# A change to a kernel

A Trainium2 kernel in Tile. Each change is traced through the code before it is run; then its result is given, and at the end why.

## The inputs

From the reference program:

~~~python
D_MODEL = 1024
BATCH = 1
SEQ = 256
DEPTH = 1
CHUNK = 64
EPS = 1e-6
GLA_HEADS = 4
GLA_DK = 128
GLA_DV = 128
GLA_LOWRANK = 16
GLA_TAU = 16.0
GLA_QK = GLA_HEADS * GLA_DK
GLA_V = GLA_HEADS * GLA_DV
SGU_GROUPS = 4
SGU_GROUP_DIM = 128
SGU_BLOCK = 128
SGU_W = SGU_GROUPS * SGU_GROUP_DIM
PEER_HEADS = 8
PEER_DKEY = 256
PEER_NKEYS = 128
PEER_TOPK = 16
PEER_EXPERTS = PEER_NKEYS * PEER_NKEYS
PEER_TOKEN_BLOCK = 128
IN_COLS = (GLA_QK, GLA_QK, GLA_V, GLA_V, GLA_LOWRANK, SGU_W, SGU_W, D_MODEL, D_MODEL)
IN_WIDTH = sum(IN_COLS)
GRID_W = 64
CTX_LEN = 256
RET_HEADS = 4
RET_DK = 256
RET_DV = 512
RET_CHUNK = 128
FOURIER_GROUPS = 4
FOURIER_DG = 256
D_FF = 2816
ROPE_BASE = 10000.0
N_MOD = 9
RET_QK = RET_HEADS * RET_DK
RET_V = RET_HEADS * RET_DV
FOURIER_W = FOURIER_GROUPS * FOURIER_DG
IN_COLS_2 = 2 * RET_QK + 2 * RET_V + FOURIER_W + 2 * D_MODEL
_drawn_inputs = setup_inputs
def setup_inputs(seed=0):
    out = dict(first_inputs(seed))
    for name, value in second_inputs(seed + 1).items():
        if name != "x":
            out[name + "_2"] = value
    return out
def setup_inputs(seed=0):
    import zlib
    import numpy as np
    out = dict(_drawn_inputs(seed))
    spreads = {}
    factors = {'gla_norm_g': 3.865,
     'sgu_ln_g': 6.014,
     'sgu_ln_b': 6.093,
     'sgu_b': 3.85,
     'final_g': 2.771,
     'c_ctx_2': 3.789,
     'b_ada_2': 3.154,
     'norm_ffn1_2': 8.0,
     'norm_mix_2': 8.0,
     'ret_gn_w_2': 25.823,
     'norm_ffn2_2': 31.095,
     'norm_final_2': 8.103}
    for name, (base, spread) in spreads.items():
        noise = np.random.default_rng([zlib.crc32(name.encode()), seed]).standard_normal(out[name].shape)
        drawn = base * np.exp(spread * noise) if base else spread * noise
        out[name] = __import__('jax').numpy.asarray(drawn.astype(out[name].dtype))
    for name, factor in factors.items():
        out[name] = (out[name] * factor).astype(out[name].dtype)
    return out
~~~

## The kernel

This version passes the check below. Parts that the changes do not touch are left out, as marked.

~~~python
from contextlib import ExitStack
import numpy as np
import concourse.bacc as _bacc
import concourse.bass as bass
import concourse.tile as _tile
from concourse import mybir
from concourse._compat import with_exitstack
from concourse.bass_utils import run_bass_kernel_spmd as _run
F32 = mybir.dt.float32
F32R = mybir.dt.float32r
F16 = mybir.dt.float16
U16 = mybir.dt.uint16
# ... lines 13 to 16 left out
P = 128
T = 256
D = 1024
KD = D // P
EPS = 1e-6
NEG = -3.0e38
NFF = 22
# ... lines 24 to 41 left out
        self.nc, self.raw, self.split = nc, raw, split
        self.ahead_raw, self.ahead_split = ahead_raw, ahead_split
        self.row, self.ahead_row, self.row_end = None, 0, 0
        self.late, self.soon = [], []
    def later(self, fn, n=0):
        self.late.append([n, fn])
# ... lines 48 to 50 left out
        fs, self.soon = self.soon, []
# ... lines 52 to 63 left out
    def run(self, items, begin=None):
# ... lines 65 to 89 left out
        for kind, ap, fn in items:
# ... lines 91 to 119 left out
def merge(main, fill, first=0, every=1.0):
    out, k, acc = [], 0, 0.0
    n = 0
    for it in main:
# ... lines 124 to 135 left out
def over(a, at, last, b):
    at = {n: list(x) for n, x in at.items()}
    total, done = sum(c for c, _ in b), 0.0
# ... lines 139 to 142 left out
    for i, it in enumerate(a):
# ... lines 144 to 148 left out
    for i, it in enumerate(a):
# ... lines 150 to 156 left out
def body(ctx, tc, I, out):
    nc = tc.nc
    act, dve, pe, pool = nc.scalar, nc.vector, nc.tensor, nc.gpsimd
    const = ctx.enter_context(tc.tile_pool(name="const", bufs=1))
# ... lines 161 to 166 left out
    em = Emit(nc, rawp, splp, RAW, 3)
    def bankA():
        return psA.tile([P, 512], F32, name="acc", tag="acc")
    def bankB():
        return psB.tile([P, 512], F32, name="wk", tag="wk")
# ... lines 172 to 176 left out
    def table(func):
        act.activation(out=dummy, in_=one, func=func)
    vec = const.tile([P, NVEC], F32, name="vec")
    modx = const.tile([P, 72], F32, name="modx")
# ... lines 181 to 194 left out
    NSCR = {"pa": 6, "pb": 3, "pd": 4}
    def scr(wk, shape=(P, 512)):
        return wk.tile(list(shape), F32, name="scr", tag="scr", bufs=NSCR[wk.name])
    def ones_sum(qs, bank=bankB):
        ps = bank()
# ... lines 200 to 212 left out
    def parts(x, gain, y, wk, ready=None, pairs=range(4)):
# ... lines 214 to 225 left out
        def squares():
            for p in pairs:
                qs.append(scr(wk))
                act.activation(out=qs[-1], in_=x[:, 2 * p:2 * p + 2, :].rearrange("p a t -> p (a t)"), func=AF.Square)
        return his, lows, squares, qs
    def parts_of(x, gain, y, wk, ready, then=None):
        his, lows, squares, qs = parts(x, gain, y, wk, ready)
        his()
        lows()
        em.later(lambda: (table(AF.Sqrt), squares()))
        if then is not None:
            em.later(then)
        return qs
    def mm3s(ps, sp, xh, xl, width):
        for k in ORDER:
            sl = slice(k * P, k * P + P)
            for (hi, lo), o in zip(sp, ps):
                pe.matmul(o, hi[:, sl], xh[:, k, :width], start=k == ORDER[0], stop=False)
                pe.matmul(o, lo[:, sl], xh[:, k, :width], start=False, stop=False)
        for k in ORDER:
            sl = slice(k * P, k * P + P)
            for (hi, lo), o in zip(sp, ps):
                pe.matmul(o, hi[:, sl], xl[:, k, :width], start=False, stop=k == ORDER[-1])
    def late_norm(x, r, gain, n, of, when, shift=None, lag=1):
        def f(d):
            hi, lo = n()
            t = of(d)
            dve.scalar_tensor_tensor(out=t, in0=x[:, d, :], scalar=gain[:, d:d + 1], in1=r, op0=ALU.mult, op1=ALU.mult)
            if shift is None:
                em.later(lambda: act.copy(hi[:, d, :], t))
                em.later(lambda: dve.tensor_tensor(out=lo[:, d, :], in0=t, in1=hi[:, d, :], op=ALU.subtract), lag)
                return
            sh = shift[:, d:d + 1]
            em.later(lambda: act.activation(out=hi[:, d, :], in_=t, func=AF.Identity, bias=sh))
            em.later(lambda: dve.scalar_tensor_tensor(out=lo[:, d, :], in0=t, scalar=sh, in1=hi[:, d, :],
                                                      op0=ALU.add, op1=ALU.subtract), lag)
        for d in range(KD):
            if when is None:
                f(d)
            else:
                em.later(lambda d=d: f(d), when[d])
    def shift_parts(c0, y):
        sh = modx[:, c0:c0 + 8].unsqueeze(2).to_broadcast([P, KD, 2])
        act.copy(y[0][:, :, T:T + 2], sh)
        dve.tensor_tensor(out=y[1][:, :, T:T + 2], in0=sh, in1=y[0][:, :, T:T + 2], op=ALU.subtract)
    def root(ps, scale=1.0 / D, bias=None):
        r = npool.tile([P, T], F32, name="rr", tag="rr", bufs=1)
        act.activation(out=r, in_=ps[:, :T], func=AF.Sqrt, bias=(eps if bias is None else bias)[:, 0:1], scale=scale)
        return r
    def unit_y(ap, y, evac, bank, width=T + 2):
        def fn(hi, lo):
            ps = bank()
            chunks(ps[:, :width], hi, lo, y(), width, ORDER)
            em.later(lambda: evac(ps))
        return ("w", ap, fn)
    def shifted(ps, wk):
        c = wk.tile([P, 1], F32, name="dc", tag="dc", bufs=4)
        dve.tensor_copy(c, ps[:, T:T + 1])
        return c
    def npair(pl, tag, width=T):
        full = T + 2 if pl is npool else T
        hi = pl.tile([P, KD, full], F32R, name=tag + "hi", tag=tag + "hi")
        lo = pl.tile([P, KD, full], F32R, name=tag + "lo", tag=tag + "lo")
        return hi[:, :, :width], lo[:, :, :width]
    def apair():
        return [npool.tile([P, T], F32R, name=n, tag=n, bufs=2) for n in ("ah", "al")]
    def split(src, hi, lo):
        act.copy(hi, src)
        dve.tensor_tensor(out=lo, in0=src, in1=hi, op=ALU.subtract)
# ... lines 295 to 297 left out
    def chunks(o, hi, lo, x, width, order=range(KD)):
        xh, xl = x
        for k in order:
            sl = slice(k * P, k * P + P)
            mm3(o, hi[:, sl], lo[:, sl], xh[:, k, :width], xl[:, k, :width], k == order[0], k == order[-1])
    def fm(ap, x, evac, bank=bankB):
        def fn(hi, lo):
            ps = bank()
            chunks(ps[:, :T], hi, lo, x(), T)
            em.later(lambda: evac(ps))
        return ("w", ap, fn)
    def tm(aps, xs, evac, bank):
        box = {}
        items = []
        for u in range(4):
            def fn(hi, lo, u=u):
                if u == 0:
                    box["ps"] = [[bank() for _ in range(2)] for _ in xs]
                for kk in range(2):
                    k = 2 * u + kk
                    sl = slice(kk * 512, kk * 512 + 512)
                    for i, x in enumerate(xs):
                        xh, xl = x()
                        for t in range(2):
                            ts = slice(t * P, t * P + P)
                            o = box["ps"][i][t]
                            pe.matmul(o, xh[:, k, ts], hi[:, sl], start=k == 0, stop=False)
                            pe.matmul(o, xh[:, k, ts], lo[:, sl], start=False, stop=False)
                            pe.matmul(o, xl[:, k, ts], hi[:, sl], start=False, stop=k == KD - 1)
                if u == 3:
                    for i in range(len(xs)):
                        for t in range(2):
                            em.later(lambda i=i, t=t: evac(i, t, box["ps"][i][t]))
            items.append(("w", aps[u], fn))
        return items
    class Acc:
        def __init__(self, bank=bankA):
            self.b, self.bank = None, bank
        def step(self, hi, lo, xh, xl, first, last):
            if first:
                self.b = [self.bank() for _ in range(4)]
            for d in range(KD):
                sl = slice(d * P, d * P + P)
                o = self.b[d // 2][:, (d % 2) * T:(d % 2) * T + T]
                mm3(o, hi[:, sl], lo[:, sl], xh, xl, first and d % 2 == 0, last and d % 2 == 1)
        def o(self, d):
            return self.b[d // 2][:, (d % 2) * T:(d % 2) * T + T]
    def gate_y(pa_, pb_, wk):
        ca, cb = shifted(pa_, wk), shifted(pb_, wk)
        s = wk.tile([P, T], F32, name="xs", tag="xs", bufs=2)
        u = E_["p"].tile([P, T], F32, name="nn", tag="nn", bufs=3)
        dve.tensor_tensor(out=s, in0=pa_[:, :T], in1=E_["r"], op=ALU.mult)
        dve.tensor_tensor(out=u, in0=pb_[:, :T], in1=E_["r"], op=ALU.mult)
        def silu():
            act.activation(out=s, in_=s, func=AF.Silu, bias=ca)
# ... lines 353 to 418 stand in the diff
        def gate_c(j):
            ps = hold.pop(("c", j))
# ... lines 421 to 487 stand in the diff
    A = ExitStack()
    pa = A.enter_context(tc.tile_pool(name="pa", bufs=1))
    hst = A.enter_context(tc.tile_pool(name="hst0", bufs=1))
    x0 = hst.tile([P, KD, T], F32, name="x0")
    nc.sync.dma_start(out=x0[:, 0:4, :], in_=I["x"][:, 0:4, :])
    act.dma_start(out=vec, in_=I["vec"])
    ones = const.tile([P, P], F32, name="ones")
    dve.memset(ones, 1.0)
    warm = bankB()
# ... lines 497 to 499 left out
    def load_cs(queue, *ns):
        for n in ns or range(2):
            queue.dma_start(out=K["cs"][n], in_=I["cc"][n].partition_broadcast(P))
    def silu_cs():
        for n in range(2):
            act.activation(out=K["cs"][n], in_=K["cs"][n], func=AF.Silu)
# ... lines 506 to 531 left out
    pool.dma_start(out=wgu, in_=I["wgu"])
# ... lines 533 to 535 left out
    def load_rest():
        for nm in rows:
            nc.sync.dma_start(out=rows[nm], in_=I[nm].partition_broadcast(P))
        nc.sync.dma_start(out=wsT, in_=I["wsT"])
        for n in range(2):
            nc.sync.dma_start(out=kT[n], in_=I[("k1", "k2")[n]])
    n1 = npair(npool, "n")
    def begin(fetch):
        his, lows, squares, S["q"] = parts(x0, V("norm1_g"), Y1(), pa)
        em.ahead_raw, em.ahead_split = 1, 0
        fetch()
        nc.sync.dma_start(out=x0[:, 4:8, :], in_=I["x"][:, 4:8, :])
        em.ahead_raw = RAW
# ... lines 549 to 554 left out
        em.ahead_split = 3
        em.later(lambda: (squares(), qsum(S["q"])))
        em.later(norm1, 2)
    def norm1():
        S["r"] = root(ones_sum(S["q"][:1], bankA))
        dve.reciprocal(out=S["r"], in_=S["r"])
        late_norm(x0, S["r"], V("norm1_g"), lambda: n1, lambda d: scr(pa)[:, :T], [0, 0, 1, 1, 2, 2, 3, 3])
# ... lines 562 to 564 left out
    pool.dma_start(out=dr, in_=I["decay"].partition_broadcast(P))
    lg = const.tile([P, 8], F32, name="lg")
    def mask_w():
# ... lines 568 to 584 left out
    def ev_tm(dst):
        def f(i, t, ps):
            act.copy(dst[:, t, :], ps)
# ... lines 588 to 595 left out
    def ev_r(j):
        def f(ps):
            dve.tensor_tensor(out=silr[:, j, :], in0=ps[:, :T], in1=S["r"], op=ALU.mult)
            em.later(lambda: act.activation(out=silr[:, j, :], in_=silr[:, j, :], func=AF.Silu))
# ... lines 600 to 610 left out
    def gla_z():
        b = [bankB() for _ in range(2)]
# ... lines 613 to 633 left out
    def gla_k(t):
        def f():
            ps = bankB()
            pe.matmul(ps, maskL, la[:, t, :], start=True, stop=True)
            def g():
                e = scr(pa)
                act.activation(out=e, in_=ps, func=AF.Exp)
                dve.tensor_tensor(out=ktm[:, t, :], in0=e, in1=ktm[:, t, :], op=ALU.mult)
            em.later(g)
        return ("e", None, f)
    def gla_dec():
        ps = bankB()
# ... lines 646 to 650 left out
    def gla_kv(c):
# ... lines 652 to 669 left out
    def gla_o(p):
        def f():
            ps = bankB()
            for hh in range(2):
                h = 2 * p + hh
                for c in range(4):
                    pe.matmul(ps[:, hh * T + c * 64:hh * T + c * 64 + 64], S["st", c][:, h, :],
                              qT[:, h, c * 64:c * 64 + 64], start=True, stop=True)
            o = pa.tile([P, 2, T], F32, name="go", tag="go", bufs=2)
            sq = scr(pa)
            def g():
                act.copy(o.rearrange("p a t -> p (a t)"), ps)
                act.activation(out=sq, in_=ps, func=AF.Square)
            em.later(g)
            S["go", p] = (o, sq)
        return ("e", None, f)
    def gla_n():
        ps = bankB()
# ... lines 688 to 699 left out
    def gla_r(p):
        def f():
            dg = scr(pa, (P, 4, P))
            for n in range(4):
                dve.tensor_scalar(out=dg[:, n, :], in0=ident, scalar1=S["gr"][:, 4 * p + n:4 * p + n + 1], scalar2=None,
                                  op0=ALU.mult)
            def g():
                S["gb", p] = bankA()
                pe.matmul(S["gb", p], ones, dg.rearrange("p n t -> p (n t)"), start=True, stop=True)
            em.later(g, 1)
        return ("e", None, f)
    def gla_y(p):
        def f():
            o, r = S["go", p][0], S["gb", p]
            dve.tensor_tensor(out=o.rearrange("p a t -> p (a t)"), in0=o.rearrange("p a t -> p (a t)"), in1=r,
                              op=ALU.mult)
            for hh in range(2):
                h = 2 * p + hh
                dve.scalar_tensor_tensor(out=o[:, hh, :], in0=o[:, hh, :], scalar=V("gla_norm_g")[:, h:h + 1],
                                         in1=silr[:, h, :], op0=ALU.mult, op1=ALU.mult)
            split(o, ya[0][:, 2 * p:2 * p + 2, :], ya[1][:, 2 * p:2 * p + 2, :])
        return ("e", None, f)
    vn = pa.tile([P, 2, 512], F32, name="vn")
    def sgu_st():
# ... lines 724 to 734 left out
    def sgu_ln(t):
        def f():
            mv, sd = S["mv", t], S["sd", t]
            dve.reciprocal(out=sd[:, 1:2], in_=sd[:, 0:1])
            n = scr(pa)
            dve.scalar_tensor_tensor(out=mv[:, 1:2], in0=mv[:, 0:1], scalar=-1.0, in1=sd[:, 1:2],
                                     op0=ALU.mult, op1=ALU.mult)
            act.activation(out=n, in_=gsv[:, t, :], func=AF.Identity, scale=sd[:, 1:2], bias=mv[:, 1:2])
            dve.tensor_tensor(out=n, in0=n, in1=rows["sgu_ln_g"], op=ALU.mult)
            dve.tensor_tensor(out=vn[:, t, :], in0=n, in1=rows["sgu_ln_b"], op=ALU.add)
        return ("e", None, f)
    def sgu_mix(p):
        def f():
            ps = bankB()
            for gg in range(2):
                g = 2 * p + gg
                for b in range(2):
                    c0 = gg * T + b * P
                    pe.matmul(ps[:, c0:c0 + P], vn[:, b, g * P:g * P + P], wsT[:, g, :], start=True, stop=True)
            def h():
                m = scr(pa, (P, 2, 2, P))
                bs = rows["sgu_b"].rearrange("p (g i) -> p g i", g=4)[:, 2 * p:2 * p + 2, :]
                dve.tensor_tensor(out=m, in0=ps.rearrange("p (g b i) -> p g b i", g=2, b=2),
                                  in1=bs.unsqueeze(2).to_broadcast([P, 2, 2, P]), op=ALU.add)
                y = m.rearrange("p g b i -> p g (b i)")
                dve.tensor_tensor(out=y, in0=y, in1=gsu[:, 2 * p:2 * p + 2, :], op=ALU.mult)
                em.later(lambda: split(y, yb[0][:, 2 * p:2 * p + 2, :], yb[1][:, 2 * p:2 * p + 2, :]))
            em.later(h)
        return ("e", None, f)
    def ev_gelu_tm(i, t, ps):
        act.activation(out=gsv[:, t, :], in_=ps, func=AF.Gelu_apprx_tanh)
    w1 = I["w1"]
    evsu = ev_act(gsu, AF.Gelu_apprx_tanh)
    evga, evgb = ev_act(sga, AF.Tanh, 0.5), ev_act(sgb, AF.Tanh, 0.5)
    def first_unit(hi, lo):
        ps, (yh, yl) = bankA(), Y1()
        for ks in (ORDER[:4], ORDER[4:]):
            for k in ks:
                for x in (yh, yl):
                    pe.matmul(ps[:, :T], hi[:, k * P:k * P + P], x[:, k, :], start=x is yh and k == ORDER[0], stop=False)
# ... lines 775 to 778 left out
    units += [unit_y(w1[9 + j], Y1, lambda ps, j=j: em.later(lambda: ev_q(j)(ps), 2 - j) if j < 3 else ev_q(j)(ps),
                     bankA if j < 3 else bankB, T) for j in range(1, 4)]
    units += [unit_y(w1[4], Y1, ev_alr, bankB, T)]
    units += [unit_y(w1[21 + j], Y1, ev_r(j), bankB, T) for j in range(4)]
    units += tm(w1[0:4], [X1], ev_tm(ktm), bankA) + tm(w1[5:9], [X1], ev_tm(vtm), bankA)
    units += tm(w1[13:17], [X1], ev_gelu_tm, bankA) + [fm(w1[17 + j], X1, evsu(j)) for j in range(4)]
    units += [fm(w1[25 + j], X1, evga(j)) for j in range(8)] + [fm(w1[33 + j], X1, evgb(j)) for j in range(8)]
    mh = pa.tile([P, KD, T], F32R, name="mh")
    ml = pa.tile([P, KD, T], F32R, name="ml")
    def branch(u, y, is_b):
        def fn(hi, lo):
            ps = bankB()
# ... lines 791 to 797 left out
            def g():
# ... lines 799 to 801 left out
                else:
# ... lines 803 to 806 left out
                    em.later(lambda: split_half(t, mh[:, j2, :], ml[:, j2, :]))
            em.later(g)
        return fn
    wb = [("w", I["wb"][u], branch(u, yb, True)) for u in range(4)]
    units += wb + [("w", I["wa"][u], branch(u, ya, False)) for u in range(4)]
    accw = Acc()
    hres = x0
    def wout(k):
        def fn(hi, lo):
            accw.step(hi, lo, mh[:, k, :], ml[:, k, :], k == 0, k == KD - 1)
            if k == KD - 1:
                wdone()
        return fn
# ... lines 820 to 824 left out
    def norm2():
        S["r"] = root(ones_sum(S["q"][:1]))
        table(AF.Gelu_apprx_tanh)
        dve.reciprocal(out=S["r"], in_=S["r"])
        hT["n2"] = npair(npool, "n")
        late_norm(hres, S["r"], V("norm2_g"), X2, lambda d: hres[:, d, :], [0, 0, 0, 0, 0, 1, 1, 1])
    units += [("w", I["wo"][k], wout(k)) for k in range(KD)]
# ... lines 832 to 841 stand in the diff
                dve.tensor_tensor_reduce(out=K["junk"] if w else raw, in0=raw, in1=K["cs"][w], scale=1.0,
                                         scalar=V("b_ada_2")[:, j:j + 1], op0=ALU.mult, op1=ALU.add,
                                         accum_out=dst[:, j:j + 1])
            if j < 40:
                dot(modc, 1)
                em.later(lambda: dot(modx, 0), 1)
            else:
                dot(modx, 0)
        return ("r", I["ada"][j], fn)
    adas = [ada(j) for j in range(72)]
    items = []
    for n, u in enumerate(units):
        items += at.get(n, []) + [u]
        if n in ADA_A:
            items.append(adas[ADA_A.index(n)])
    B = {}
# ... lines 858 to 879 left out
    def ctx_norm(name, c0, x, qs, n):
        st = {}
        def a():
# ... lines 883 to 886 left out
            for j, q in enumerate(st["q"]):
                act.activation(out=q, in_=x()[:, 2 * j:2 * j + 2, :].rearrange("p a t -> p (a t)"), func=AF.Square)
        def b(func):
            st["r"] = root(ones_sum(st["q"][:1]))
            table(func)
            dve.reciprocal(out=st["r"], in_=st["r"])
        def c(when):
            late_norm(x(), st["r"], st["g"], n, lambda d: x()[:, d, :], when, modc[:, c0:c0 + 8], 0)
        return a, lambda: qsum(st["q"]), b, c
    def ev_qc(j):
        def f(ps):
            q = B["p"].tile([P, T], F32, name="qc", tag="qc", bufs=3)
            act.copy(q, ps[:, :T])
            B["qc", j] = q
        return f
    def score(j):
        def f():
            q = B.pop(("qc", j))
            ps = bankA()
            for t in range(2):
                pe.matmul(ps[:, t * P:t * P + P], q[:, t * P:t * P + P], kT[j % 2], start=True, stop=True)
            def g():
                for t in range(2):
                    act.copy(B["s", j % 2, t][:, j // 2, :], ps[:, t * P:t * P + P])
            em.soon.append(g)
        return ("e", None, f)
    def top16(which, width):
        rep = [B["p"].tile([P, width], F32, name=f"rep{width}", tag=f"rep{width}", bufs=2) for _ in which]
# ... lines 915 to 1076 left out
    def q_bank(n):
        if n == len(S["qb"]):
            S["qb"].append(bankA() if n < 4 else bankB())
        return S["qb"][n]
    def first_units(sp):
        ps = [q_bank(n) for n in range(2)]
        mm3s([p[:, :T] for p in ps], sp, *Y1(), T)
        em.later(norm2, 1)
    def early_q(j):
        n, a = [(n, js.index(j)) for n, js in enumerate(QB) if j in js][0]
        return unit_y(I["wq"][j], Y1, lambda ps: None, lambda: q_bank(n)[:, a * T:a * T + T], T)
    NQ = 2 * len(QB)
    items += [("w", list(I["wq"][0:2]), first_units)] + [early_q(j) for j in range(2, NQ - 1)]
# ... lines 1090 to 1092 left out
    for j in range(NQ, 16):
# ... lines 1094 to 1096 left out
        if j > NQ and j % 2 == 0:
            items.append(topk(0, (j - NQ) // 2 - 1))
        items.append(fm(I["wq"][j], X2, ev_qc(j)))
# ... lines 1100 to 1111 left out
    for g in range(T // NG):
        for n, it in enumerate(gbuild(0, g)):
            gb.setdefault(GB0 + g * GB1 // 31 + 2 * n, []).append(it)
    for b in range(2):
        gb[GB0 + GB1 + 3 + b] = [E(lambda b=b: ready(b, B["G", 0][:, b, :]))]
# ... lines 1117 to 1134 left out
    def load_ctx(n):
        pool.dma_start(out=part(40 + 4 * n, 4), in_=I["ctx"][:, 4 * n:4 * n + 4, :])
    def load_rows():
        em.rows(lambda n: flat(part(28 + 4 * (n % 3), 4)), 2, ADA_C)
    accp = Acc()
    def ready(b, a):
        ah, al = apair()
        split(a, ah, al)
        C["a", b] = (ah, al)
    def ready1(b):
# ... lines 1145 to 1148 left out
        elif n + 8 < 32:
# ... lines 1150 to 1153 left out
    def expert_v(b):
        def fn(hi, lo):
            ah, al = C.pop(("a", b))
            accp.step(hi, lo, ah, al, b == 0, b == P - 1)
            if b == P - 1:
                done_c()
            elif b < 62:
                em.soon.append(lambda: ready(b + 2, B["G", 0][:, b + 2, :]))
            elif b < P - 2:
                em.soon.append(lambda: ready1(b + 2))
        return fn
    E_ = {}
    Ex = ExitStack()
    def open_pd():
        Gx.close()
        Sx.close()
        pd = Ex.enter_context(tc.tile_pool(name="pd", bufs=1))
        E_["p"] = pd
        E_["x"] = pd.tile([P, KD, T], F32, name="x")
        h1 = pd.tile([P, KD, T], F32, name="h1")
        E_["h1"] = h1
        pool.dma_start(out=h1, in_=hD)
# ... lines 1176 to 1190 left out
    def done_c():
        pd, x, h1, fg = E_["p"], E_["x"], E_["h1"], V("final_g")
        def add(d):
            dve.tensor_tensor(out=h1[:, d, :], in0=accp.o(d), in1=h1[:, d, :], op=ALU.add)
        E_["q"] = parts_of(h1, E_["g"], E_["y"], pd, add)
    def rest_c():
        pd, x, h1, qs, fg = E_["p"], E_["x"], E_["h1"], E_["q"], V("final_g")
        ps = bankA()
        for k in range(KD):
            pe.matmul(ps[:, :T], E_["w"][:, k, :], qs[k // 2][:, (k % 2) * T:(k % 2) * T + T], start=k == 0,
                      stop=k == KD - 1)
# ... lines 1202 to 1208 stand in the diff
        def sum_x():
            s1 = ones_sum(qs[:1])
            E_["r1"] = scr(pd)[:, :T]
            act.activation(out=E_["r1"], in_=s1[:, :T], func=AF.Sqrt, bias=eps[:, 0:1], scale=1.0 / D)
            table(AF.Silu)
        def x_c(d):
            dve.scalar_tensor_tensor(out=x[:, d, :], in0=h1[:, d, :], scalar=fg[:, d:d + 1], in1=E_["r1"],
# ... lines 1216 to 1220 left out
        for n, f in enumerate(steps):
            em.later(f, 2 * n + 8)
    def ev(b):
        return ("w", I["pv"][b], expert_v(b))
    first = []
# ... lines 1226 to 1232 stand in the diff
             50: lambda: load_early(5), 52: lambda: load_ctx(0), 54: lambda: load_ctx(1), 55: silu_cs,
             56: lambda: load_early(6), 58: lambda: load_early(7), 60: load_rows}
    for b in range(64):
        if b == 44:
            first.append(E(open_rows))
        first += [ev(b)]
        first += places.get(b, [])
        if b in loads:
            first.append(E(loads[b]))
# ... lines 1242 to 1247 left out
    steps = [[a] for a in adas[n:ADA_C]] + [[("e", None, f)] for f in (
        lambda: (nc_pair(), table(AF.Sqrt), nca()), ncq, lambda: em.later(lambda: ncb(AF.Silu)),
        lambda: em.later(lambda: ncc([0, 1, 2, 3, 4, 5, 6, 7])))]
    items += [("e", None, open_c)] + first + [("e", None, Cgx.close)]
    for i, u in enumerate(second):
        items.append(u)
        if i > 1 and i % 3 == 0 and steps:
            items += steps.pop(0)
    assert not steps
    items += [("e", None, em.flush), ("e", None, open_pd), ev(P - 2), ev(P - 1)]
    def gain_of(pl, name, c0):
        g = pl.tile([P, KD], F32, name="gain", tag="gain", bufs=3)
        dve.scalar_tensor_tensor(out=g, in0=modx[:, c0:c0 + 8], scalar=1.0, in1=V(name), op0=ALU.add, op1=ALU.mult)
        return g
    def half_gate(c0, factor):
        hg = E_["p"].tile([P, KD], F32, name="hg", tag="hg", bufs=2)
        dve.tensor_scalar(out=hg, in0=modx[:, c0:c0 + 8], scalar1=factor, scalar2=None, op0=ALU.mult)
        return hg
    def add_to_x(acc, hg):
        x = E_["x"]
        def add(d):
            dve.scalar_tensor_tensor(out=x[:, d, :], in0=acc.o(d), scalar=hg[:, d:d + 1], in1=x[:, d, :],
                                     op0=ALU.mult, op1=ALU.add)
        return add
    def x_prep(name, c0, g0, factor, y):
        E_["hg"] = half_gate(g0, factor)
        E_["g"] = gain_of(E_["p"], name, c0 + 8)
        E_["y"] = y()
# ... lines 1276 to 1287 stand in the diff
    Mx, Kx, Ax = ExitStack(), ExitStack(), ExitStack()
    def open_d():
        M["p"] = Mx.enter_context(tc.tile_pool(name="pm", bufs=1))
        M["ctx"] = M["p"].tile([P, KD, T], F32, name="ctx", tag="cx", bufs=1)
# ... lines 1292 to 1305 stand in the diff
            E_["r"] = root(ones_sum(E_["q"][:1], bankA))
            table(func)
            dve.reciprocal(out=E_["r"], in_=E_["r"])
        em.later(f, 3)
    def f1_done(acc):
        x = E_["x"]
        add = add_to_x(acc, E_["hg"])
        for d in ORDER:
            add(d)
        def squares():
            table(AF.Sqrt)
            E_["q"] = [scr(E_["p"]) for _ in range(4)]
            for j, q in enumerate(E_["q"]):
                act.activation(out=q, in_=flat(x[:, 2 * j:2 * j + 2, :]), func=AF.Square)
            x_sums(AF.Exp)
        def norm():
# ... lines 1322 to 1334 stand in the diff
        return M["nc"]
    def ctx_done():
        hg = E_["p"].tile([P, KD], F32, name="hgc")
        dve.tensor_scalar(out=hg, in0=modc[:, 16:24], scalar1=0.5, scalar2=None, op0=ALU.mult)
        for d in ORDER:
            dve.scalar_tensor_tensor(out=M["ctx"][:, d, :], in0=accc.o(d), scalar=hg[:, d:d + 1],
                                     in1=M["ctx"][:, d, :], op0=ALU.mult, op1=ALU.add)
        M["nc"] = [y[:, :, :T] for y in ypair()]
        a, q, b, c = ctx_norm("norm_mix_2", 24, lambda: M["ctx"], lambda: [scr(E_["p"]) for _ in range(4)], XC)
        em.later(lambda: (table(AF.Sqrt), a()))
        em.later(q, 1)
        em.later(lambda: (b(AF.Exp), c(range(KD))), 3)
    def open_k():
        E_["fx"].close()
        ps = Mx.enter_context(tc.tile_pool(name="psg", bufs=1))
# ... lines 1350 to 1360 left out
        pool.dma_start(out=M["rope"], in_=I["tab"][:, 0:2 * T].rearrange("p (a t) -> p a t", a=2))
        E_["fx"] = ExitStack()
        E_["fp"] = E_["fx"].enter_context(tc.tile_pool(name="pe", bufs=1))
# ... lines 1364 to 1382 left out
    def dist_x():
        pf = E_["fp"]
# ... lines 1385 to 1392 left out
    def dist_c():
        w = E_["fp"].tile([P, 2, 384], F32, name="dw", tag="dw", bufs=1)
# ... lines 1395 to 1408 left out
    def decay_c(h):
        if h % 2 == 0:
            M["de"] = E_["fp"].tile([P, 2, 384], F32, name="de", tag="dk" if h else "dx", bufs=1)
# ... lines 1412 to 1414 left out
    def qk(h, which):
        def rot(ps):
            M["ps"] = ps
        def rot2(ps1):
# ... lines 1419 to 1421 left out
            t = [scr(pd, (P, 2, T)) for _ in range(2)]
# ... lines 1423 to 1428 left out
            em.later(lambda: split(u, *dst))
        def both(n, f):
            def fn(hi, lo):
                ps = bankB()
                chunks(ps[:, T:], hi, lo, XC(), T)
                chunks(ps[:, :T], hi, lo, XN(), T)
                em.later(lambda: (f(ps), split(ps[:, T:], *[m[:, n, :] for m in M["kc"]])))
            return ("w", I["wqk"][8 + 2 * h + n], fn)
        if which:
            return [both(0, rot), both(1, rot2)]
        return [fm(I["wqk"][2 * h], XN, rot), fm(I["wqk"][2 * h + 1], XN, rot2)]
    def ev_v(i, t, ps):
        hi, lo = M["vc" if i else "vx"]
# ... lines 1442 to 1448 left out
    def gunit(h, j):
        def ev(ps):
            act.activation(out=E_["h1"][:, 4 * (h % 2) + j, :], in_=ps[:, :T], func=AF.Silu)
            if j == 3:
                table(AF.Sqrt)
        return fm(I["wg"][4 * h + j], XN, ev)
# ... lines 1455 to 1475 left out
    def att_o(h):
        def f():
# ... lines 1478 to 1481 left out
            for p in range(2):
# ... lines 1483 to 1493 left out
                for cc in range(2):
                    c = 2 * p + cc
                    dve.scalar_tensor_tensor(out=n[:, cc, :], in0=ps[:, cc * T:cc * T + T],
                                             scalar=V("ret_gn_w_2")[:, 4 * h + c:4 * h + c + 1],
                                             in1=E_["h1"][:, 4 * (h % 2) + c, :], op0=ALU.mult, op1=ALU.mult)
                ns.append(n)
                if s is None:
# ... lines 1501 to 1506 left out
    def att_n(h):
        def f():
            ns, s = M.pop(("o", h))
            pd = E_["p"]
            p2 = bankB()
# ... lines 1512 to 1520 left out
    def att_y(h):
        def f():
            yh, yl = M["y"][h]
            for p, n in enumerate(M.pop(("n", h))):
                em.later(lambda p=p, n=n: split(n, yh[:, 2 * p:2 * p + 2, :], yl[:, 2 * p:2 * p + 2, :]), p)
        return ("e", None, f)
    accr = Acc()
    def pret(h, c):
        def fn(hi, lo):
            yh, yl = M["y"][h]
            k = 4 * h + c
            accr.step(hi, lo, yh[:, c, :], yl[:, c, :], k == 0, k == 15)
            def times(d):
                dve.scalar_tensor_tensor(out=M["sga"][:, d, :], in0=M["sga"][:, d, :], scalar=1.0,
                                         in1=accr.o(d), op0=ALU.add, op1=ALU.mult)
            if k == 15:
                for d in range(KD):
                    em.later(lambda d=d: times(d), d // 2)
        return fn
    def ev_f(g):
        def f(i, t, ps):
            act.copy(M["f"][:, t, g * 512:g * 512 + 512], ps)
        return f
    def open_four():
# ... lines 1545 to 1550 left out
        pool.dma_start(out=M["csl"], in_=I["tab"][:, 512:1028].rearrange("p (a t) -> p a t", a=2))
        pool.dma_start(out=M["cd"], in_=I["tab"][:, 1028:1796].rearrange("p (s a t) -> p s a t", s=3, a=2))
        M["fo"] = npair(po, "fo")
        M["m"] = npair(po, "m")
    def four1(g, a):
        def f():
            ps = bankB()
# ... lines 1558 to 1562 left out
            em.soon.append(lambda: act.copy(q, ps[:, 0:258]))
        return ("e", None, f)
    def four2(g):
        def f():
            ps = bankB()
# ... lines 1568 to 1574 left out
            def parts():
# ... lines 1576 to 1580 left out
                (em.late_now if g == 3 else em.later)(lambda: split(o, M["fo"][0][:, 2 * g:2 * g + 2, :], M["fo"][1][:, 2 * g:2 * g + 2, :]))
            em.soon += [lambda: act.copy(q, ps[:, 258:387]), parts]
# ... lines 1583 to 1591 left out
    accm = Acc()
    def mixout(k):
        def fn(hi, lo):
            if k == KD - 3:
                x_prep("norm_ffn2_2", 48, 40, 1.0, lambda: npair(npool, "n", T + 2))
            accm.step(hi, lo, M["m"][0][:, k, :], M["m"][1][:, k, :], k == 0, k == KD - 1)
            if k == KD - 1:
                x_parts(accm)
        return fn
    def open_f2():
        Kx.close()
        Mx.close()
        E_["fp"] = E_["fx"].enter_context(tc.tile_pool(name="pf2", bufs=1))
    def f2_done(acc):
        x, pd, gf = E_["x"], E_["p"], V("norm_final_2")
        add = add_to_x(acc, E_["hg"])
        qs = []
        for p in range(4):
            add(2 * p + 1)
            add(2 * p)
            qs.append(scr(pd))
# ... lines 1613 to 1619 left out
            c = slice(2 * p, 2 * p + 2)
            dve.tensor_tensor(out=x[:, c, :], in0=x[:, c, :], in1=r.unsqueeze(1).to_broadcast([P, 2, T]), op=ALU.mult)
            (nc.sync if p % 2 == 0 else act).dma_start(out=out[:, c, :], in_=x[:, c, :])
    def f2_prep():
# ... lines 1624 to 1634 stand in the diff
    items += f1 + [("e", None, open_k)]
    items += [fm(I["wga"][j], XN, ev_gate("sga", j), bankA if j < 4 else bankB) for j in range(8)]
    items += [fm(I["wgf"][j], XN, ev_gate("sgf", j), bankB if j < 6 else bankA) for j in range(8)]
    items.append(("e", None, open_f))
    for g in range(2):
        items += tm(I["wf"][4 * g:4 * g + 4], [XN], ev_f(g), bankB if g else bankA)
    pr = [[("w", I["pr"][4 * h + c], pret(h, c)) for c in range(4)] for h in range(4)]
    left = []
    for h in range(4):
        g = [gunit(h, j) for j in range(4)]
        v = tm(I["wv"][4 * h:4 * h + 4], [XN, XC], ev_v, bankA)
# ... lines 1646 to 1651 left out
    items += [("e", None, open_four)] + pr[2][:2] + [four1(0, 0), four1(0, 1)] + pr[2][2:3]
    items += [four1(1, 0), four1(1, 1), four2(0)] + pr[2][3:] + [four1(2, 0), four1(2, 1), four2(1)] + pr[3][:2]
    items += [four1(3, 0), four1(3, 1), four2(2)] + pr[3][2:3]
    items += [four2(3)] + pr[3][3:]
# ... lines 1656 to 1662 stand in the diff
    Ex.close()
def _cols(w):
    c = w.shape[1] // P
    return w.reshape(KD, P, c, P).transpose(2, 1, 0, 3).reshape(c, P, 1024)
# ... lines 1667 to 1686 left out
def _arrays(x):
# ... lines 1688 to 1697 left out
    w2 = x["w_in_2"][0]
    eo = np.concatenate([h * 256 + np.concatenate([np.arange(0, 256, 2), np.arange(1, 256, 2)]) for h in range(4)])
    fr = np.concatenate([g * 256 + np.concatenate([np.arange(129), np.arange(255, 128, -1)]) for g in range(4)])
    a = {
        "x": x["x"][0].reshape(T, KD, P).transpose(2, 1, 0),
        "ctx": x["ctx_2"][0].reshape(T, KD, P).transpose(2, 1, 0),
        "cc": np.concatenate([x["c_2"], x["c_ctx_2"][None]], 0),
        "vec": np.concatenate([_fmv(x[n].reshape(-1)) for n, _ in VEC], 1),
# ... lines 1706 to 1717 left out
        "f13a": _cols(x["w13_ffn1_2"][0]), "f2a": x["w2_ffn1_2"][0].reshape(NFF, P, D),
        "f13b": _cols(x["w13_ffn2_2"][0]), "f2b": x["w2_ffn2_2"][0].reshape(NFF, P, D),
        "wqk": np.concatenate([_cols(w2[:, 0:1024][:, eo]), _cols(w2[:, 1024:2048][:, eo])], 0),
        "wv": _moving(w2[:, 2048:4096]), "wg": _cols(w2[:, 4096:6144]),
        "wf": _moving(w2[:, 6144:7168]), "wga": _cols(w2[:, 7168:8192]), "wgf": _cols(w2[:, 8192:9216]),
# ... lines 1723 to 1739 left out
~~~

## The check

Each version is built for the chip and then run in the instruction-level simulator with its race detector on. The run must end, and the outputs must be finite and agree with the reference within bounds. A version can fail by a data race, a semaphore race, a deadlock, NaN or inf, wrong values, a read of memory that it has not written, or a refusal by the build. The simulator fills memory that was never written with NaN and refuses most reads of bytes that still belong to an earlier tile. Tile gives a tile its slot at its first write; tiles of one tag take their slots in the order in which the code first writes them, while other ready work may be reordered; a deadlock over slots is found when the kernel is built. The race detector takes semaphore waits and drains, with what follows from them, as order. Queue order serves between TensorE's matmuls and transposes, except in the row-tile case below; on another engine it does not order a compute instruction's write after an earlier compute instruction's read, whatever the distance. It also counts as data races, when nothing orders them, two engines on one PSUM bank and 32-partition quadrant, reads included; two matmuls from different row tiles of one tiling mode into one bank and quadrant; and two Pool instructions in which different Q7 cores both read or both write the same 16 partitions, the cores being counted from each operand's start partition. A wait on an engine's compute instruction covers its earlier compute instructions. Most reads of SBUF or PSUM bytes last written under another tensor's name are refused, padding included.

## Change 1, to the kernel above

~~~diff
--- before.py
+++ after.py
@@ -353,66 +353,7 @@
         def prod():
             dve.scalar_tensor_tensor(out=s, in0=u, scalar=cb[:, 0:1], in1=s, op0=ALU.add, op1=ALU.mult)
         return s, silu, prod
-    def ffn(w13, w2, x, wk, done, rest):
-        acc = Acc()
-        hold = {}
-        items = []
-        W = T + 2
-        def gate(j):
-            s, silu, prod = gate_y(hold.pop(("ps", j, 0)), hold.pop(("ps", j, 1)), wk())
-            def low():
-                hold["m", j] = apair()
-                split(s, *hold["m", j])
-            if j < 2:
-                silu()
-                em.later(prod, 1)
-                em.later(low, 1)
-            else:
-                hold["low", j] = low
-                if j == NFF - 1:
-                    silu()
-                    prod()
-                else:
-                    em.later(silu)
-                    em.later(prod, 1)
-        def bank(j, half):
-            hold["ps", j, half] = bankA() if j == 2 else bankB()
-            return hold["ps", j, half][:, :W]
-        def up0(sp):
-            ps = [bank(0, n) for n in range(2)]
-            mm3s(ps, sp, *x(), W)
-        def up(j, half):
-            def fn(hi, lo):
-                chunks(bank(j, half), hi, lo, x(), W)
-                if half == 0:
-                    em.later(lambda: gate(j))
-            return fn
-        def down(j):
-            def fn(hi, lo):
-                mh, ml = hold.pop(("m", j))
-                acc.step(hi, lo, mh, ml, j == 0, j == NFF - 1)
-                f = hold.pop(("low", j + 2), None)
-                if f is not None and j + 2 == NFF - 1:
-                    em.soon.append(f)
-                elif f is not None:
-                    em.later(f, 1)
-                if j == NFF - 1:
-                    done(acc)
-            return fn
-        def begun():
-            rest()
-            em.later(lambda: gate(0), 1)
-        items += [("w", [w13[0], w13[NFF]], up0), ("e", None, begun)]
-        for j in range(1, NFF):
-            items.append(("w", w13[NFF + j], up(j, 1)))
-            items.append(("w", w13[j], up(j, 0)))
-            if 2 < j < NFF - 1:
-                for n in (0, 1) if j == 3 else (j - 2,):
-                    items.append(("w", w2[n], down(n)))
-        for n in range(3):
-            items.append(("w", w2[NFF - 3 + n], down(NFF - 3 + n)))
-        return items
-    def ffn_both(w13, w2, y, nx, nc_, mc, wk, done, rest):
+    def ffn(w13, w2, y, nx, wk, done, rest, early, ctx=None, mc=None):
         acc = Acc()
         hold = {}
         items = []
@@ -421,67 +362,94 @@
             s = wk().tile([P, T], F32, name="cs", tag="cs", bufs=1)
             act.activation(out=s, in_=ps[:, 0:T], func=AF.Silu)
             dve.tensor_tensor(out=s, in0=s, in1=ps[:, T:], op=ALU.mult)
-            em.later(lambda: split(s, *[m[:, j, :] for m in mc()]))
+            em.later(lambda: split(s, *mc(j)))
         def gate(j):
             pa_, pb_ = hold.pop(("ps", j, 0)), hold.pop(("ps", j, 1))
+            both = ctx is not None and j >= early
+            if j < early:
+                s, silu, prod = gate_y(pa_, pb_, wk())
+            else:
+                w = 2 * T if both else T
+                f = wk().tile([P, w], F32, name="s2", tag="s2", bufs=2)
+                s = f[:, :T]
+                def silu():
+                    act.activation(out=f, in_=pa_[:, :w], func=AF.Silu)
+                def prod():
+                    dve.tensor_tensor(out=f, in0=f, in1=pb_[:, :w], op=ALU.mult)
+            def low():
+                hold["m", j] = apair()
+                split(s, *hold["m", j])
+                if both:
+                    split(f[:, T:], *mc(j))
             if j < 2:
-                s, silu, prod = gate_y(pa_, pb_, wk())
+                silu()
+                em.later(prod, 0 if ctx is not None else 1)
+                em.later(low, 1)
+                return
+            hold["low", j] = low
+            if ctx is not None or j == NFF - 1:
                 silu()
                 prod()
             else:
-                s2 = wk().tile([P, 2, T], F32, name="s2", tag="s2", bufs=2)
-                f = s2.rearrange("p a t -> p (a t)")
-                act.activation(out=f, in_=pa_, func=AF.Silu)
-                dve.tensor_tensor(out=f, in0=f, in1=pb_, op=ALU.mult)
-                s = s2[:, 0, :]
-            def low():
-                hold["m", j] = apair()
-                split(s, *hold["m", j])
-                if j >= 2:
-                    split(s2[:, 1, :], *[m[:, j, :] for m in mc()])
-            em.later(low)
+                em.later(silu)
+                em.later(prod, 1)
+        def bank(j, half):
+            if ctx is None:
+                return bankA() if j == 2 else bankB()
+            return bankA() if j == half == 1 else bankB()
         def up0(sp):
-            c = hold["c", 0] = bankB()
-            for n, (hi, lo) in enumerate(sp):
-                chunks(c[:, n * T:n * T + T], hi, lo, nc_(), T)
-            ps = [bankB() for _ in sp]
+            if ctx is not None:
+                c = hold["c", 0] = bankB()
+                for n, (hi, lo) in enumerate(sp):
+                    chunks(c[:, n * T:n * T + T], hi, lo, ctx(), T)
+            ps = [bank(0, n) for n in range(2)]
             hold["ps", 0, 0], hold["ps", 0, 1] = ps
             mm3s([p[:, :T + 2] for p in ps], sp, *y(), T + 2)
-            em.later(lambda: gate_c(0))
+            if ctx is not None:
+                em.later(lambda: gate_c(0))
         def up(j, half):
             def fn(hi, lo):
-                ps = hold["ps", j, half] = bankA() if j == half == 1 else bankB()
-                if j == 1:
-                    if half == 1:
-                        hold["c", 1] = bankA()
-                    chunks(hold["c", 1][:, half * T:half * T + T], hi, lo, nc_(), T)
+                ps = hold["ps", j, half] = bank(j, half)
+                if j >= early:
+                    w = T if ctx is None else 2 * T
+                    chunks(ps[:, :w], hi, lo, nx(), w)
+                else:
+                    if ctx is not None:
+                        if half == 1:
+                            hold["c", j] = bankA()
+                        chunks(hold["c", j][:, half * T:half * T + T], hi, lo, ctx(), T)
                     chunks(ps[:, :T + 2], hi, lo, y(), T + 2)
-                else:
-                    chunks(ps[:, T:], hi, lo, nc_(), T)
-                    chunks(ps[:, :T], hi, lo, nx(), T)
                 if half == 0:
-                    if j == 1:
-                        em.later(lambda: gate_c(1))
+                    if j < early and ctx is not None:
+                        em.later(lambda: gate_c(j))
                     em.later(lambda: gate(j))
             return fn
         def down(j):
             def fn(hi, lo):
                 mh, ml = hold.pop(("m", j))
                 acc.step(hi, lo, mh, ml, j == 0, j == NFF - 1)
+                f = hold.pop(("low", j + 2), None)
+                if f is not None and ctx is None and j + 2 == NFF - 1:
+                    em.soon.append(f)
+                elif f is not None:
+                    em.later(f, 0 if ctx is not None else 1)
                 if j == NFF - 1:
                     done(acc)
             return fn
         def begun():
             rest()
-            em.later(lambda: gate(0))
+            em.later(lambda: gate(0), 0 if ctx is not None else 1)
         items += [("w", [w13[0], w13[NFF]], up0), ("e", None, begun)]
         for j in range(1, NFF):
             items.append(("w", w13[NFF + j], up(j, 1)))
             items.append(("w", w13[j], up(j, 0)))
-            if j > 1:
+            if ctx is not None and j > 1:
                 items.append(("w", w2[j - 2], down(j - 2)))
-        for n in range(2):
-            items.append(("w", w2[NFF - 2 + n], down(NFF - 2 + n)))
+            elif 2 < j < NFF - 1:
+                for n in (0, 1) if j == 3 else (j - 2,):
+                    items.append(("w", w2[n], down(n)))
+        for n in range(NFF - 2 if ctx is not None else NFF - 3, NFF):
+            items.append(("w", w2[n], down(n)))
         return items
     hT = {}
     S = {}
@@ -832,10 +800,11 @@
     E = lambda f: ("e", None, f)
     def first_rows():
         em.rows(lambda n: pa.tile([P, 1024], F32, name="row", tag="row", bufs=2), 2, len(ADA_A))
-    at = {7: [E(load_rest)], 20: [E(mask_w), gla_kv(0)], 3: [E(lambda: load_cs(act, 0))], 5: [E(lambda: load_cs(act, 1))], 9: [E(silu_cs)], 10: [E(gla_z)],
-          12: [E(first_rows)], 15: [gla_k(1)], 17: [gla_k(0)], 18: [E(gla_dec)], 21: [gla_kv(1)],
-          22: [gla_kv(2)], 23: [gla_kv(3)], 26: [E(sgu_st), gla_o(0), gla_o(1)], 29: [E(gla_n)], 30: [sgu_ln(0)],
-          31: [sgu_ln(1)], 33: [gla_r(0)], 34: [sgu_mix(0), sgu_mix(1)], 37: [gla_r(1)], 39: [gla_y(0)], 42: [gla_y(1)]}
+    at = {3: [E(lambda: load_cs(act, 0))], 5: [E(lambda: load_cs(act, 1))], 7: [E(load_rest)], 9: [E(silu_cs)],
+          10: [E(gla_z)], 12: [E(first_rows)], 15: [gla_k(1)], 17: [gla_k(0)], 18: [E(gla_dec)],
+          20: [E(mask_w), gla_kv(0)], 21: [gla_kv(1)], 22: [gla_kv(2)], 23: [gla_kv(3)],
+          26: [E(sgu_st), gla_o(0), gla_o(1)], 29: [E(gla_n)], 30: [sgu_ln(0)], 31: [sgu_ln(1)], 33: [gla_r(0)],
+          34: [sgu_mix(0), sgu_mix(1)], 37: [gla_r(1)], 39: [gla_y(0)], 42: [gla_y(1)]}
     def ada(j):
         def fn(raw):
             def dot(dst, w):
@@ -1202,7 +1171,13 @@
         E_["r"] = root(ps, bias=eps2)
         table(AF.Silu)
         dve.reciprocal(out=E_["r"], in_=E_["r"])
-        late_norm(h1, E_["r"], E_["g"], NX, lambda d: x[:, d, :], None, modx[:, 0:8], 0)
+        late_norm(h1, E_["r"], E_["g"], lambda: [m[:, :, 0:T] for m in NX()], lambda d: x[:, d, :], None,
+                  modx[:, 0:8], 0)
+        def ctx_too(n):
+            for m in range(2):
+                act.copy(NX()[m][:, 4 * n:4 * n + 4, T:], B["n"][m][:, 4 * n:4 * n + 4, :])
+        for n in range(2):
+            em.later(lambda n=n: ctx_too(n), n)
         em.later(silu_cs, 2)
         def add(a, b):
             dve.tensor_tensor(out=qs[a], in0=qs[a], in1=qs[b], op=ALU.add)
@@ -1226,7 +1201,7 @@
     places = {}
     for g in range(T // NG):
         for n, it in enumerate(gbuild(1, g)):
-            places.setdefault(58 * g // 31 + 2 * n, []).append(it)
+            places.setdefault((58 * g + 30) // 31 + 2 * n, []).append(it)
     places[60].append(E(lambda: em.later(lambda: gated(0))))
     loads = {36: lambda: load_early(0), 38: lambda: load_early(1), 40: lambda: load_early(2),
              42: lambda: load_early(3), 44: lambda: load_cs(pool, 0), 46: lambda: load_cs(pool, 1), 48: lambda: load_early(4),
@@ -1276,12 +1251,16 @@
         shift_parts(c0, E_["y"])
     def x_parts(acc):
         E_["q"] = parts_of(E_["x"], E_["g"], E_["y"], E_["p"], add_to_x(acc, E_["hg"]), lambda: qsum(E_["q"]))
-    def x_rest(func=AF.Silu):
+    def rest_f2():
         def f():
             E_["r"] = root(ones_sum(E_["q"][:1], bankA))
-            table(func)
+            table(AF.Silu)
             dve.reciprocal(out=E_["r"], in_=E_["r"])
+        def norm():
+            E_["nx"] = [E_["fp"].tile([P, KD, T], F32R, name=n) for n in ("nxh", "nxl")]
+            late_norm(E_["x"], E_["r"], E_["g"], NX, lambda d: E_["h1"][:, d, :], range(KD), modx[:, 48:56])
         em.later(f)
+        em.later(norm, 2)
     def XN():
         return E_["n"]
     M = {}
@@ -1292,14 +1271,18 @@
         pool.dma_start(out=M["ctx"], in_=I["ctx"])
         E_["fx"] = ExitStack()
         fp = E_["fp"] = E_["fx"].enter_context(tc.tile_pool(name="pf", bufs=1))
-        M["mc"] = [fp.tile([P, NFF, T], F32R, name=n) for n in ("mch", "mcl")]
-        E_["nx"] = [fp.tile([P, KD, T], F32R, name=n) for n in ("nxh", "nxl")]
+        M["mc"] = [fp.tile([P, NFF - KD, T], F32R, name=n) for n in ("mch", "mcl")]
+        E_["nx"] = [fp.tile([P, KD, 2 * T], F32R, name=n) for n in ("nxh", "nxl")]
         K["cs"] = [fp.tile([P, 1024], F32, name=n) for n in ("csx2", "csc2")]
         K["junk"] = fp.tile([P, 1024], F32, name="junk2")
         load_cs(pool)
         em.rows(lambda n: fp.tile([P, 1024], F32, name="row", tag="row", bufs=3), 3, 72)
     def NX():
         return E_["nx"]
+    def mc(j):
+        t, c = (B["n"], j - 2) if j in MCN else (M["mc"], j if j < 2 else j - KD)
+        return [m[:, c, :] for m in t]
+    MCN = range(2, 2 + KD)
     def x_sums(func):
         em.later(lambda: qsum(E_["q"]))
         def f():
@@ -1322,13 +1305,13 @@
             E_["n"] = npair(npool, "n")
             late_norm(x, E_["r"], E_["g"], XN, lambda d: scr(E_["p"])[:, :T], range(KD), modx[:, 24:32])
         em.later(squares, 1)
-        em.later(norm, 6)
+        em.later(norm, 9)
     accc = Acc(bankB)
+    DC = [*MCN] + [j for j in range(NFF) if j not in MCN]
     def down_c(j):
         def fn(hi, lo):
-            mh, ml = M["mc"]
-            accc.step(hi, lo, mh[:, j, :], ml[:, j, :], j == 0, j == NFF - 1)
-            if j == NFF - 1:
+            accc.step(hi, lo, *mc(j), j == DC[0], j == DC[-1])
+            if j == DC[-1]:
                 ctx_done()
         return ("w", I["f2a"][j], fn)
     def XC():
@@ -1624,11 +1607,11 @@
         table(AF.Sqrt)
         E_["hg"] = half_gate(64, 0.5)
     YN = lambda: E_["y"]
-    f1 = ffn_both(I["f13a"], I["f2a"], YN, NX, lambda: B["n"], lambda: M["mc"], lambda: E_["fp"], f1_done, rest_c)
+    f1 = ffn(I["f13a"], I["f2a"], YN, NX, lambda: E_["fp"], f1_done, rest_c, 2, lambda: B["n"], mc)
     def x_gain(name, c0, g0, factor):
         E_["hg"] = half_gate(g0, factor)
         E_["g"] = gain_of(E_["p"], name, c0 + 8)
-    f1 += [down_c(j) for j in range(NFF)]
+    f1 += [down_c(j) for j in DC]
     f1[8:-3] = spread(f1[8:-3], adas[ADA_C:])
     i = [n for n, it in enumerate(f1) if it[0] == "w"][-NFF - 2]
     f1[i:i] = [("e", None, lambda: x_gain("norm_mix_2", 24, 16, 0.5))]
@@ -1656,7 +1639,7 @@
     items += [fm(I["pf"][j], lambda: M["fo"], ev_four(j)) for j in range(8)]
     items += [("w", I["wo2"][k], mixout(k)) for k in range(8)]
     items.append(("e", None, open_f2))
-    items += ffn(I["f13b"], I["f2b"], YN, lambda: E_["fp"], f2_done, x_rest)
+    items += ffn(I["f13b"], I["f2b"], YN, NX, lambda: E_["fp"], f2_done, rest_f2, 4)
     items[-2:-2] = [("e", None, f2_prep)]
     em.run(items, begin)
     E_["fx"].close()
~~~

### Trace

1. The hunks, in order.
   - `ffn` and `ffn_both` become one `ffn(..., nx, wk, done, rest, early, ctx, mc)`. It touches PSUM tags acc and wk, SBUF tags cs, s2, xs, nn, dc, ah and al, and the `hold` keys.
   - `at` is re-sorted.
   - `rest_c` writes only `[:, :, 0:T]` of NX, and `ctx_too` copies `B["n"]` into columns T to 2T.
   - `places` is shifted by 30/31 of a step.
   - `x_rest` becomes `rest_f2`, which makes new `nxh`/`nxl` tiles and runs `late_norm` over them.
   - `open_d`: `mc` has 14 rows instead of 22, and `nx` is 2T wide. `mc(j)` maps rows 2 to 9 onto `B["n"]`.
   - `norm` moves from lag 6 to lag 9, and `down_c` follows `DC`.
   - The two calls pass `early` 2 with `ctx`, and `early` 4 without.

2. `at`: keys 3, 5, 7, 9, 10, 12, 15, 17, 18, 20 and onwards carry the same entries as before. `at.get(n, [])` looks up by key, so dict order has no effect. Closed.

3. Space in `pf`: `mc` falls by 8 rows x 256 x 4 B x 2 = 16384 B. `nx` grows by 8 x 256 x 4 B x 2 = 16384 B. The net is zero.

4. Does `mc(j)` stay in bounds? j = 0, 1 give rows 0, 1. j = 2 to 9 give rows 0 to 7 of `B["n"]`. j = 10 to 21 give rows 2 to 13 of a 14-row tile. The rows are disjoint. `DC` is 2 to 9, 0, 1, 10 to 21, with start at 2 and stop at 21, so each is summed once.

5. Is `B["n"]` overwritten while still needed as the context? Its readers are `up0`, `up(1, 1)`, `up(1, 0)` and `ctx_too`. Its first writer is `low(2)`, queued by `down(0)`, which follows `up(2, 0)`. All the reads come earlier in the code, and Tile tracks the write after read. Closed. Whether a later `npair(npool, "n")` shares its slot cannot be read, since `nc_pair` is left out. Rows 2 to 9 are the first eight `down_c`, and lag 9 fits that.

6. Are the columns T to 2T of NX written before `up(2, 1)`? `rest_c` runs inside `begun`, at f1 item 1. `ctx_too(0)` has lag 0 and `ctx_too(1)` lag 1. Items 2 and 3 are `up(1, 1)` and `up(1, 0)`, and item 4 is `up(2, 1)`. Two ticks therefore pass first. The x columns use `when=None` with lag 0, so t is formed at once and hi and lo follow. Closed on a tick per item.

7. The first ffn, `hold["low", j]`: `down(0)` follows `up(2, 0)`, which queues `gate(2)` with lag 0. The old `ffn` depended on the same adjacency at j = 4 (`up(4, 0)` then `down(2)` popping `("low", 4)`), so a lag-0 entry does run before the next unit's function. `gate(21)` runs before `down(19)`, which queues `low(21)`. That runs before `down(20)`, and `down(21)` pops `("m", 21)`. At a middle trip, `down(10)` queues `low(12)`, which `down(12)` uses after `up(14, 0)`. The apair slots (2) hold m(j-1) and m(j), as `down(j-2)` has already read its own.

8. Operands: `act.activation` reads up to 512 fp32 of one bank. `dve.tensor_tensor` takes one PSUM input, `pb_`, and the SBUF tile `f`. Both are legal by the Trainium skill's PSUM page, which limits a VectorE instruction to one tensor input from PSUM. A 512-column matmul fits one bank.

9. Second ffn, banks: for j from 4 to 20, `pa_` and `pb_` stay live until `silu` (lag 0) and `prod` (lag 1) after the gate. Items between gate(6) and `up(8, 1)` are `down(4)`, `up(7, 1)`, `up(7, 0)` and `down(5)`, so both reads are queued before the pair after next is needed. No cycle appears.

10. Second ffn, NX: `rest_f2` queues `f` at lag 0 and `norm` at lag 2. Only `norm` creates the `nx` tiles, and it calls `late_norm(..., NX, ..., range(KD), modx[:, 48:56])` with the default `lag=1`. So `f(d)` is queued with lag d. Each `f(d)` then queues the write of `hi[:, d, :]` at lag 0 and that of `lo[:, d, :]` at lag 1. Who writes rows 5 to 7 before `up(4, 1)` reads them?

11. The items after `begun` in this list, one tick each: 1 `up(1, 1)`, 2 `up(1, 0)`, 3 `up(2, 1)`, 4 `up(2, 0)`, 5 `up(3, 1)`, 6 `up(3, 0)`, 7 `down(0)`, 8 `down(1)`, 9 `up(4, 1)`. No adas are spread here; `f2_prep` sits only before the last two.
    `norm` fires at tick 3. `f(0)` fires at tick 4, `f(3)` at 7, `f(5)` at 9 and `f(7)` at 11. Writes of hi: row 0 at tick 5, row 4 at 9, row 7 at 12. Writes of lo: row 0 at 6, row 7 at 13.

12. `up(4, 1)` has j >= early = 4, so it runs `chunks(ps[:, :w], hi, lo, nx(), w)` over k = 0 to 7 in one call. At tick 9 at least rows 5 to 7 of hi and rows 4 to 7 of lo have no writer yet in the code. Tile orders a read only behind writes already traced, so these matmuls cannot be held for them.

13. Does another counting save it? If a nested lag-0 entry runs in the same tick, `f(7)` and its hi come at tick 10 and lo at 11, still past 9. If `begun` itself ticks first, everything moves one tick earlier, and under the step 11 count lo row 7 lands at 12. With both shifts, hi row 7 is at 9 and lo row 7 at 10, still one late for lo. Only several ticks per item would save it. The run loop is left out, but the move from lag 6 to 9 against eight `down_c` units fits one per item.

14. Where do those bytes stand? `nxh` and `nxl` are new tiles of `pf2`, opened after `Kx` and `Mx` closed. Their rows 5 to 7 either hold an earlier tile's bytes or were never written. The first FFN avoided this with `when=None`, and the old second `ffn` read only `y`, which `x_parts` finished beforehand.

15. `places`: for the last g the old key is 58g//31, and adding 30 before the division moves a key by at most one, so key 60 remains plausible. `ready1` and `gbuild` are left out, and this stays undecided.

16. Weighing: the first FFN's reuse of `B["n"]` and `mc` closes on the printed order. The second FFN's normalised input is spread over more ticks than lie ahead of its first reader, on every schedule, under each one-tick-per-item count. The forecast is a read of `nx` rows that nothing has yet written; the doubt lies in the unseen run loop.

Verdict before the run: it reads memory that it has not written, or goes out of bounds (chance of passing: 27 in 100).

### Result

The version read memory that it had not written, or went out of bounds.

~~~text
RuntimeError: Attempt to read data for sbuf tensor nxl_21412 (id: 2630) accessed memory that's potentially conflicting with
  - y23_19721 (line 1357, id: 2439)
~~~

## Trying a fix

Steps 10 to 13 found it: the reader is `up(4, 1)`, and `nxl_21412` is the low tile made in `rest_f2`. Line 1357 belongs to `y23_19721`, the bytes' earlier owner. The repair must queue every row's writers before that unit; `range(KD)` delays them.

~~~diff
--- before.py
+++ after.py
@@ -1259,5 +1259,5 @@
         def norm():
             E_["nx"] = [E_["fp"].tile([P, KD, T], F32R, name=n) for n in ("nxh", "nxl")]
-            late_norm(E_["x"], E_["r"], E_["g"], NX, lambda d: E_["h1"][:, d, :], range(KD), modx[:, 48:56])
+            late_norm(E_["x"], E_["r"], E_["g"], NX, lambda d: E_["h1"][:, d, :], None, modx[:, 48:56])
         em.later(f)
         em.later(norm, 2)
~~~

With `None`, `norm` forms all eight rows in `h1` at once, and hi and lo follow at lags 0 and 1. By the trace's count the last lo comes at about tick 5, against `up(4, 1)` at tick 9. No tile or space is added, and each row of `h1` is separate. The spread norm in `f1_done` still ends within 22 `down_c` units. A race or wrong values late in the second FFN could have been hidden, which is the main doubt. Chance of passing: 85 in 100.

The patched version passed the check.

The pass bears out that the eight rows' writers must be issued, and not only queued with `em.later`, before the first unit that reads them all; it was not run on a chip. The patch cures the fault and adds no wait beyond that. It gives up the spreading of the second FFN's norm over later units, so all eight rows are formed at one point. The tick numbers in the forecast rest on one tick per item, a guess at the left-out run loop.

## Why change 1 failed

The deciding rule comes from the check: most reads of bytes that still belong to an earlier tile are refused, as this one was. Tile can hold a read only behind writes that the code has already issued. Before the change the second `ffn` read only `y`, which `x_parts` prepares, and the first wrote its normalised input with `when=None`.

A chip would be harmed, though this was not run: the matmuls are issued before the writes in the code, so nothing makes them wait, and they would multiply leftover bytes.

The trace in hindsight. Steps 10 to 12 decided it, and they hold. Step 13's variants also hold: `lo` row 7 at 11, 12 or 10, all after 9. Steps 6, 11 and 13 rest on one tick per item, a guess at the unprinted run loop that the result fits.

The pass of the patched version, which keeps the rest of the change, settles for the simulator step 15's doubt about `places` and step 5's about a later `npair(npool, "n")`. Neither was a second fault.

To carry over. When a unit is switched to read a tile filled by queued, staggered writes, add up every lag, including the nested ones for the low half, and compare the last write of each row with the first unit that reads that row.
